# A change to a kernel

A Trainium2 kernel in raw Bass. Each change is traced through the code before it is run; then its result is given, and at the end why.

## The inputs

From the reference program:

~~~python
D_MODEL = 1024
BATCH = 1
SEQ = 512
DEPTH = 2
N_MIXERS = 2
N_ATTN_LAYERS = (DEPTH + 1) // 2
N_RWKV_LAYERS = DEPTH // 2
HEAD_DIM = 64
N_HEADS = D_MODEL // HEAD_DIM
N_META = 16
BLOCK = 128
D_FF = ((-(-8 * D_MODEL // 3)) + 255) // 256 * 256
DECAY_LORA = max(32, int(round(1.8 * D_MODEL ** 0.5 / 32)) * 32)
AAA_LORA = max(32, int(round(1.8 * D_MODEL ** 0.5 / 32)) * 32)
MV_LORA = max(32, int(round(1.3 * D_MODEL ** 0.5 / 32)) * 32)
GATE_LORA = max(32, int(round(0.6 * D_MODEL ** 0.8 / 32)) * 32)
RMS_EPS = 1e-6
GN_EPS = 64e-5
L2_EPS = 1e-12
kernel_name = 'hybrid_stickbreak_rwkv7_block'
_drawn_inputs = setup_inputs
def setup_inputs(seed: int = 0) -> dict:
    key = jax.random.key(seed)
    ks = jax.random.split(key, 32)
    D, H, N, F = D_MODEL, N_HEADS, HEAD_DIM, D_FF
    NA, NR = N_ATTN_LAYERS, N_RWKV_LAYERS
    def nrm(k, shape, scale):
        return jax.random.normal(k, shape, jnp.float32) * scale
    return {
        'x': nrm(ks[0], (BATCH, SEQ, D), 1.0),
        'meta_tokens': nrm(ks[1], (N_META, D), 1.0),
        'attn_norm': 1.0 + nrm(ks[2], (NA, D), 0.05),
        'w_qkv': nrm(ks[3], (NA, D, 3 * D), D ** -0.5),
        'w_o_attn': nrm(ks[4], (NA, D, D), D ** -0.5),
        'rwkv_norm': 1.0 + nrm(ks[5], (NR, D), 0.05),
        'rwkv_mu': jax.random.uniform(ks[6], (NR, 6, D), jnp.float32),
        'w_rkv': nrm(ks[7], (NR, 3, D, D), D ** -0.5),
        'w_o_rwkv': nrm(ks[8], (NR, D, D), D ** -0.5),
        'w0': jax.random.uniform(ks[9], (NR, D), jnp.float32, minval=-6.5, maxval=-1.5),
        'w1': nrm(ks[10], (NR, D, DECAY_LORA), D ** -0.5),
        'w2': nrm(ks[11], (NR, DECAY_LORA, D), DECAY_LORA ** -0.5),
        'a0': nrm(ks[12], (NR, D), 0.1),
        'a1': nrm(ks[13], (NR, D, AAA_LORA), D ** -0.5),
        'a2': nrm(ks[14], (NR, AAA_LORA, D), AAA_LORA ** -0.5),
        'v0': 1.0 + nrm(ks[15], (NR, D), 0.1),
        'v1': nrm(ks[16], (NR, D, MV_LORA), D ** -0.5),
        'v2': nrm(ks[17], (NR, MV_LORA, D), MV_LORA ** -0.5),
        'g1': nrm(ks[18], (NR, D, GATE_LORA), D ** -0.5),
        'g2': nrm(ks[19], (NR, GATE_LORA, D), GATE_LORA ** -0.5),
        'k_k': 0.85 + nrm(ks[20], (NR, D), 0.05),
        'k_a': 1.0 + nrm(ks[21], (NR, D), 0.05),
        'r_k': nrm(ks[22], (NR, H, N), 0.1),
        'ln_x_w': 1.0 + nrm(ks[23], (NR, D), 0.05),
        'ln_x_b': nrm(ks[24], (NR, D), 0.01),
        'ffn_norm': 1.0 + nrm(ks[25], (DEPTH, D), 0.05),
        'w_ffn_in': nrm(ks[26], (DEPTH, D, 2 * F), D ** -0.5),
        'w_ffn_out': nrm(ks[27], (DEPTH, F, D), F ** -0.5),
        'final_norm': 1.0 + nrm(ks[28], (D,), 0.05),
    }
def setup_inputs(seed=0):
    import zlib
    import numpy as np
    out = dict(_drawn_inputs(seed))
    spreads = {}
    factors = {'w1': 2.951,
     'w2': 2.902,
     'a0': 3.776,
     'v0': 72.452,
     'k_k': 2.712,
     'ln_x_w': 2.853,
     'ln_x_b': 8.0,
     'v1': 2.739,
     'v2': 2.753}
    for name, (base, spread) in spreads.items():
        noise = np.random.default_rng([zlib.crc32(name.encode()), seed]).standard_normal(out[name].shape)
        drawn = base * np.exp(spread * noise) if base else spread * noise
        out[name] = jnp.asarray(drawn.astype(out[name].dtype))
    for name, factor in factors.items():
        out[name] = (out[name] * factor).astype(out[name].dtype)
    return out
~~~

## The kernel

This version passes the check below. Parts that the changes do not touch are left out, as marked.

~~~python
import math
import concourse.bass as bass
from concourse import mybir
from concourse.alu_op_type import AluOpType as ALU
from contextlib import ExitStack
F32 = mybir.dt.float32
F32R = mybir.dt.float32r
BF16 = mybir.dt.bfloat16
ACT = mybir.ActivationFunctionType
ds = bass.ds
P = 128
D = 1024
T = 528
META = 16
SEQ = T - META
KT = D // P
# ... lines 17 to 20 left out
H = 16
# ... lines 22 to 26 left out
C = 64
CHUNKS = -(-T // C)
# ... lines 29 to 31 left out
W = 16
# ... lines 33 to 50 left out
def setup(nc, d, ctx):
# ... lines 52 to 54 left out
    k.sb = lambda name, shape, dt=F32: ctx.enter_context(nc.sbuf_tensor(name, shape, dt))
# ... lines 56 to 58 left out
    k.raw_base = -(-nc.sbuf_base // 32) * 32
# ... lines 60 to 88 left out
    k.inv_kept, k.turned_kept = kept("inverse_kept"), kept("inverse_turned_kept")
# ... lines 90 to 93 left out
def load_unit(k, sp, j, src, kt):
    rows, _, cols = src.shape
    sp.dma_start(k.raw[j][0:rows, 0:kt, 0:cols], src).then_inc(k.raw_loaded[j].h, 16)
# ... lines 97 to 102 left out
    def __init__(self, src, kt, bodies, fresh=False):
        self.src, self.kt, self.bodies = src, kt, bodies
# ... lines 105 to 135 left out
class Attention:
# ... lines 137 to 202 left out
    def scalar(self, act):
        k, d, b, nc = self.k, self.d, self.b, self.k.nc
        gain = vcol(k, 'attn_norm')
        for n, (name, which) in enumerate(VECTORS):
            src = d['rwkv_mu'][0] if name == 'mu' else d[name]
            if name == 'final_norm':
                src = src.rearrange("(a f) -> a f", a=1)
            if name == 'r_k':
                src = src.rearrange("a h n -> a (h n)")
# ... lines 212 to 457 left out
    def tensor(self, pe, out):
# ... lines 459 to 470 left out
        def products(i, t, c):
            j, out = i % 2, self.banks(i)[c]
            hi, lo = k.x_hi[:, t, c * HALF:c * HALF + HALF], k.x_lo[:, t, c * HALF:c * HALF + HALF]
            for n, (w, x) in enumerate(((k.w_hi[j], hi), (k.w_hi[j], lo), (k.w_lo[j], hi))):
                done = mm(out, w[:, t, :], x, start=t == 0 and n == 0, stop=t == KT - 1 and n == 2)
            if t == KT - 1:
                done.then_inc(self.half_d.h if c == 0 else k.unit_done[j].h, 1)
# ... lines 478 to 629 left out
        out.append(Gemm(columns(w_in, (0, KT), lambda i, j, half=half: j * FT + half * FHALF + i), KT, FHALF,
                        fresh=fresh and half == 0))
# ... lines 632 to 675 left out
    before = ((FIRST_PAIRS + 1) // 2, FIRST_PAIRS // 2)[pair_set(q)]
# ... lines 677 to 679 left out
    def at(name, shape, offset, dt=F32):
# ... lines 681 to 688 left out
    b.gate, up0, up1, b.acc, sq0, sq1 = (at(x, [P, T], rows + i * row) for i, x in enumerate(
        ("gate", "up0", "up1", "acc", "row_sq0", "row_sq1")))
# ... lines 691 to 717 left out
class Mlp:
# ... lines 719 to 821 left out
    def wait_units_freed(self, eng, q):
# ... lines 823 to 825 left out
        elif q == FIRST_PAIRS + 1:
            self.wait_freed(eng, self.out_unit(0, KT - 2))
            self.wait_freed(eng, self.out_unit(0, KT - 1))
    def load_pair(self, sp, q):
# ... lines 830 to 832 left out
        elif q == 1:
            self.wait_weights(sp, self.plain_unit(PLAIN - 1))
            self.wait_weights(sp, self.plain_unit(PLAIN - 1) + 1)
        else:
# ... lines 837 to 839 left out
            elif q == FIRST_PAIRS + 1:
                self.wait_weights(sp, self.out_unit(0, KT - 2))
                self.wait_weights(sp, self.out_unit(0, KT - 1))
        gate, up = self.pair_srcs[q]
        sp.dma_start(raw[:, 1:3].rearrange("p a t c -> p (a t) c"), up).then_inc(signal.h, 16)
        sp.dma_start(raw[:, 3], gate[:, 0:KQ]).then_inc(signal.h, 16)
        sp.dma_start(raw[:, 0], gate[:, KQ:KT]).then_inc(signal.h, 16)
    def load_unit(self, sp, i):
        src, kt = self.srcs[i]
        unit_load(self.k, sp, self.u0 + i, src, kt)
# ... lines 850 to 896 left out
    def keep(self, act, q, which):
        s, banks = self.s, self.b.sets[pair_set(q)].banks
        self.wait_of(act, (s.one, s.six, s.seven)[which], q)
        if which == 0:
            self.wait_units_freed(act, q)
            if q >= 2:
                self.wait_of(act, s.rows, pair_before(q), 2, 2)
        elif which == 1:
            if q >= 2:
                self.wait_of(act, s.c12, q - 2)
            else:
                act.wait_ge(s.t.h, s.t.at(4 * self.n + 4))
        elif q:
            self.wait_of(act, s.c22, q - 1)
        self.k.nc.scalar.activation((banks[2], self.b.holes[1 + q % 2], self.b.holes[3])[which], banks[0], ACT.Copy)\
            .then_inc(s.kept.h, 1)
    def silu_late(self, act, q):
        self.wait_of(act, self.s.c22, q)
        cols = self.tokens(1)
        self.k.nc.scalar.activation(self.b.gate[:, cols], self.b.gate[:, cols], ACT.Silu, scale=-1.0).then_inc(self.s.sg.h, 1)
    def silu_early(self, act, q):
        self.wait_of(act, self.s.four, q)
        self.wait_row(act, q - 1)
        self.k.nc.scalar.activation(self.b.gate[:, self.tokens(0)], self.b.sets[pair_set(q)].banks[0], ACT.Silu, scale=-1.0)\
# ... lines 921 to 937 left out
    def scalar(self, act, b):
        k, nc = self.k, self.k.nc
        for m in range(KT):
# ... lines 941 to 950 left out
            elif m == 5:
# ... lines 952 to 958 left out
        def plain_silu(c):
            self.wait_freed(act, self.plain_unit(c))
            nc.scalar.activation(b.gate[:, self.t0:T], b.gate[:, self.t0:T], ACT.Silu).then_inc(self.sg_r.h, 1)
# ... lines 962 to 982 left out
        self.keep(act, 0, 0)
        self.high_raw(act, 1)
        self.middle_high(act, 3)
        self.keep(act, 0, 1)
        self.high_sums(act, 1, 1)
        for half in range(2):
            last = self.last_pair(half)
            for q in self.pairs(half):
# ... lines 991 to 993 left out
                if not begun:
                    self.keep(act, q - 1, 2)
                    self.silu_late(act, q - 1)
                self.keep(act, q, 0)
# ... lines 998 to 1005 left out
                self.keep(act, q, 1)
# ... lines 1007 to 1010 left out
            self.keep(act, last, 2)
# ... lines 1012 to 1017 left out
            elif half == 1:
                self.next_norm(act, b)
            else:
                for m in range(KT - 2):
# ... lines 1022 to 1024 left out
                    elif m == 4:
# ... lines 1026 to 1059 left out
    def gate_late(self, dve, q):
# ... lines 1061 to 1063 left out
        self.k.nc.vector.tensor_tensor(self.b.gate[:, self.tokens(1)], self.b.sets[pair_set(q)].banks[1], self.b.holes[3],
# ... lines 1065 to 1071 left out
    def row_late(self, dve, q):
# ... lines 1073 to 1075 left out
        self.k.nc.vector.tensor_tensor(up, up, self.b.gate[:, self.tokens(1)], ALU.mult).then_inc(self.s.rows.h, 1)
    def row_early(self, dve, q):
        self.wait_of(dve, self.s.sg, q, 2, 2)
        self.wait_of(dve, self.s.two, q)
        self.k.nc.vector.tensor_tensor(self.b.up[(q + PLAIN) % 2][:, self.tokens(0)], self.b.sets[pair_set(q)].banks[2],
                                       self.b.gate[:, self.tokens(0)], ALU.mult).then_inc(self.s.rows.h, 1)
# ... lines 1082 to 1085 left out
    def input_sum(self, dve, i):
# ... lines 1087 to 1089 left out
        elif i == 1:
# ... lines 1091 to 1108 left out
    def vector(self, dve, b):
        k, nc = self.k, self.k.nc
        def accumulate(m):
# ... lines 1112 to 1115 left out
            elif m > 1:
# ... lines 1117 to 1119 left out
        def accumulate_tail(m, c=0):
# ... lines 1121 to 1124 left out
            elif m > 1:
# ... lines 1126 to 1149 left out
        def last_halves():
# ... lines 1151 to 1153 left out
            for c in range(2):
                for m in range(KT):
# ... lines 1156 to 1160 left out
                    for at, op in enumerate(ops + [''] * (4 - len(ops))):
# ... lines 1162 to 1165 left out
                        if op:
# ... lines 1167 to 1169 left out
                            elif op[0] == 'M':
# ... lines 1171 to 1173 left out
        for m in range(KT):
# ... lines 1175 to 1182 left out
            elif m == 4:
                self.second_sum(dve, 0)
                self.fourth_sum(dve, 0)
            elif m == 5:
                self.low_raw(dve, 0)
            elif m == 6:
# ... lines 1189 to 1192 left out
        def plain_gate(c):
# ... lines 1194 to 1197 left out
            nc.vector.tensor_tensor(self.cols(b.gate), self.psum(g), self.cols(k.rstd), ALU.mult).then_inc(self.freed(g), 1)
# ... lines 1199 to 1204 left out
        def plain_product(c):
# ... lines 1206 to 1208 left out
            nc.vector.tensor_tensor(up, up, b.gate[:, self.t0:T], ALU.mult).then_inc(self.prod_r.h, 1)
# ... lines 1210 to 1251 left out
        for half in range(2):
# ... lines 1253 to 1288 left out
            for m in range(KT):
# ... lines 1290 to 1294 left out
                elif half == 0 and m == 3:
                    self.second_sum(dve, FIRST_PAIRS)
                    self.fourth_sum(dve, FIRST_PAIRS)
                elif half == 0 and m == 4:
                    self.low_raw(dve, FIRST_PAIRS)
                elif half == 0 and m == 6:
# ... lines 1301 to 1425 left out
    def pair_product(self, pe, q, bank, w_hi, w_lo, x, start):
        out = self.b.sets[pair_set(q)].banks[bank]
        for t in range(KQ):
            for n, (w, x_part) in enumerate(((w_hi, x[0]), (w_hi, x[1]), (w_lo, x[0]))):
# ... lines 1430 to 1441 left out
    def product_one(self, pe, q):
# ... lines 1443 to 1448 left out
        elif q >= 2:
# ... lines 1450 to 1483 left out
    def tensor(self, pe, b):
# ... lines 1485 to 1490 left out
        def products(i, rows, x_hi, x_lo, count):
            for c in range(len(self.spans)):
                for t in rows:
                    done = self.part(pe, i, t, x_hi, x_lo, count, c)
            return done
        self.first.finish(pe, self)
        for m in range(3, KT):
            u = begin(m)
            products(m, range(KT), b.o_hi, b.o_lo, KT).then_inc(k.unit_done[u % 2].h, 1)
        def row_sums():
            pe.wait_ge(self.acc_r.h, KT)
            for c, (at, size) in enumerate(self.spans):
                done = nc.tensor.matmul(k.psx[:, c, 0:size], k.ones[:], b.acc[:, at:at + size], start=True, stop=True)
            done.then_inc(self.sum_r.h, 1)
        for i in range(KT, KT + 2 * PLAIN):
# ... lines 1506 to 1517 left out
            else:
                products(i, range(KT), b.x_hi, b.x_lo, KT).then_inc(k.unit_done[u % 2].h, 1)
        for half in range(2):
# ... lines 1521 to 1531 left out
            for m in range(2 * KT if halved else KT):
# ... lines 1533 to 1535 left out
                if m == 0:
# ... lines 1537 to 1539 left out
                    for c in spans:
                        for t in range(FHALF - 1):
# ... lines 1542 to 1546 left out
                            elif c == 0 and t == 5:
# ... lines 1548 to 1563 left out
    def part(self, pe, i, t, x_hi, x_lo, count, c):
# ... lines 1565 to 1568 left out
        for n, (w, x) in enumerate(((w_hi, hi), (w_hi, lo), (w_lo, hi))):
# ... lines 1570 to 1579 left out
def mlp_last(k, wo, stages, output, r):
    b = mlp_memory(k, 1, r, SEQ // 2)
    b.o_hi, b.o_lo = k.x_hi, k.x_lo
    b.diag = k.nc.alloc_sbuf_tensor_at("diag", [P, KT, P], F32, offset=r.base)
# ... lines 1584 to 1589 left out
def build_program(nc, d, out):
    with ExitStack() as ctx:
# ... lines 1592 to 1603 left out
        chunks = chunk_stage(k, r, lora['g2'], lora['wo'])
        output = Output(k, r, chunks)
        last = mlp_last(k, lora['wo'], g_ffn[1], output, r)
        with nc.Block() as block:
            @block.sync
            def _(sp):
# ... lines 1610 to 1612 left out
                chunks.sync(sp)
# ... lines 1614 to 1616 left out
            def _(act):
# ... lines 1618 to 1620 left out
                chunks.scalar(act)
# ... lines 1622 to 1624 left out
            def _(dve):
# ... lines 1626 to 1628 left out
                chunks.vector(dve)
# ... lines 1630 to 1632 left out
            def _(pool):
# ... lines 1634 to 1636 left out
                chunks.gpsimd(pool)
                last.gpsimd(pool, last.b)
            @block.tensor
            def _(pe):
# ... lines 1641 to 1643 left out
                chunks.tensor(pe)
# ... lines 1645 to 1667 left out
class Area:
    def __init__(self, nc, at, end):
        self.nc, self.at, self.end = nc, at, end
    def tile(self, name, shape, dt=F32):
# ... lines 1672 to 1677 left out
        return self.nc.alloc_sbuf_tensor_at(name, shape, dt, offset=at)
# ... lines 1679 to 1685 left out
class Front:
    def __init__(self, k, d, r, mus, lora, u0):
# ... lines 1688 to 1692 left out
        self.small_srcs = [lora[name].src(0, 0) for name in ('v', 'w')]
        self.widths = [LORA[name][2] for name in ('v', 'w')]
        self.narrow = {A1: LORA['a'][2], G1 + 1: G_REST}
        for second, name in ((V2, 'v'), (W2, 'w'), (A2, 'a')):
            self.srcs[second] = lora[name].src(0, 1)
        self.srcs[A1] = lora['a'].src(0, 0)
        for j in range(2):
            self.srcs[G1 + j] = lora['g1'].src(0, j)
        for units, name in ((V_UNITS, 'v_big'), (K_UNITS, 'k'), (R_UNITS, 'r')):
            for m, i in enumerate(units):
                self.srcs[i] = lora[name].src(m // 2, m % 2)
# ... lines 1704 to 1711 left out
    def small_sync(self, sp):
        for n, src in enumerate(self.small_srcs):
            sp.dma_start(self.r.small_raw[n][:], src).then_inc(self.small_in.h, 16)
# ... lines 1715 to 1728 left out
    def src(self, i, j):
# ... lines 1730 to 1846 left out
    def scalar(self, act):
# ... lines 1848 to 1884 left out
        def square(m):
            if m >= 2:
                act.wait_ge(self.sums_d.h, m - 1)
            self.wait_freed(act, K_UNITS[m] if m else W2)
            nc.scalar.activation(r.sq[m % 2][:].rearrange("p (a b) -> p a b", a=2), real(r.kk_in, m), ACT.Square,
                                 scale=vcol(k, 'k_k')(m))
            nc.scalar.activation(r.sq_hi[m % 2][:].rearrange("p (a b) -> p a b", a=2), real(r.kk_in, m), ACT.Square,
                                 scale=vcol(k, 'k_k')(m)).then_inc(self.sq_r.h, 1)
# ... lines 1893 to 1953 left out
        square(0)
# ... lines 1955 to 1962 left out
        square(1)
        self.weights_hi(act, 16)
        gate_hidden(0)
        square(2)
# ... lines 1967 to 1969 left out
        square(3)
# ... lines 1971 to 1973 left out
        square(4)
# ... lines 1975 to 1977 left out
        square(5)
# ... lines 1979 to 1981 left out
        square(6)
# ... lines 1983 to 1987 left out
        square(7)
# ... lines 1989 to 2245 left out
    def tensor(self, pe, second_sums):
# ... lines 2247 to 2252 left out
        def row_products(i, n, c, beside=None, each=3):
# ... lines 2254 to 2256 left out
            for a, (w, x) in enumerate(((k.w_hi[j], hi), (k.w_hi[j], lo), (k.w_lo[j], hi))):
# ... lines 2258 to 2304 left out
        def small_row(which, n, c):
# ... lines 2306 to 2308 left out
            for a, (w, x) in enumerate(((w_hi, hi), (w_hi, lo), (w_lo, hi))):
# ... lines 2310 to 2313 left out
        def head_sums(*ms):
            for m in ms:
# ... lines 2316 to 2318 left out
                for half in range(2):
                    for a, x in enumerate((r.sq_hi, r.sq_lo)):
# ... lines 2321 to 2324 left out
        def spread(*ms):
            for m in ms:
# ... lines 2327 to 2329 left out
                elif m >= 2:
# ... lines 2331 to 2395 left out
def chunk_masks(k, ch, pool):
# ... lines 2397 to 2402 left out
    for hp in range(2):
# ... lines 2404 to 2406 left out
        view = ch.cross[rows, :].rearrange("p (g w) -> p g w", w=W)
        steps.append((view, ALU.is_ge, 0.0, 0, [[-2 * W, C // (2 * W)], [0, W]], 1))
        steps.append((view, ALU.is_ge, 0.0, W - 1, [[2 * W, C // (2 * W)], [0, W]], -1))
# ... lines 2410 to 2418 left out
LANES, BLOCK, LANE = H * C // W, W * W, W * C + W
# ... lines 2420 to 2423 left out
def chunk_stage(k, r, g2, wo):
    nc = k.nc
    with ExitStack() as tmp:
        below, spent, above = Area(nc, k.low_base, k.w_base), Area(nc, k.w_base, k.high_base), Area(nc, r.first_end, r.kept)
        def sb(name, shape, dt=F32):
            return (below if name in BELOW else spent if name in SPENT else above).tile(name, shape, dt)
        ch = r.ch
        ch.state = sb("state", [P, KT, C])
        bkt = [sb(f"bkt{q}", [P, KT, 2, C]) for q in range(2)]
        uv, arm = ([sb(f"{n}{q}", [P, H, C]) for q in range(2)] for n in ("uv", "arm"))
        xt, av, xs = ([sb(f"{n}{q}", [P, KT, C]) for q in range(2)] for n in ("xt", "av", "xs"))
        w_end = [sb(f"w_end{q}", [P, KT, 1]) for q in range(2)]
# ... lines 2436 to 2443 stand in the diff
        (wend_r, lps, low_r, tb_d, bkt_r, tv_d, uvv_r, quad, arm_r, av_d, av_r, xt_r, xs_r, t_d, t_r, quarter_r, dx_d, w_d,
         wt_r, u_d, u_r, y_d, y_r, s_d, s_step, state_r, settled, zero_r, low_out, lane_in, lane_step,
         inv_r, inv_out, inv_in, bk_r) = (
# ... lines 2447 to 2465 left out
        bk_raw = k.nc.alloc_sbuf_tensor_at("bk_late", [P, 2, KT, 2, C], F32, offset=k.raw_base + 4 * KT * C)
# ... lines 2467 to 2469 left out
        def by_lanes(t):
            return t.rearrange("h (b f) -> (h b) f", b=C // W)[:, 0:W * C].rearrange("l (i c) -> l i c", c=C)[:, :, 0:W]
# ... lines 2472 to 2474 left out
            return slice(C * half, C * half + C)
        def square(t):
# ... lines 2477 to 2482 stand in the diff
            for c in range(CHUNKS):
                step(c, c + 1, c % 2, c + 1 < CHUNKS)
        res_in, g_in, g_split, gate_d, gate_r = (
            k.sem(n) for n in ("res_in", "g2_in", "g2_split", "gate_done", "gate_out"))
# ... lines 2487 to 2493 left out
        def sync(sp):
            def keep_low(n):
                sp.wait_ge(low_r.h, n + 1)
                if n >= 2:
                    sp.wait_ge(lane_in.h, 16 * (n - 1))
                for half in range(2):
                    sp.dma_start(by_heads(k.low_kept[n % 2], half), low[n % 3][half_rows(half), :, :]).then_inc(low_out.h, 16)
            def fetch_lanes(n):
                sp.wait_ge(low_out.h, 32 * (n + 1))
                if n >= 2:
                    sp.wait_ge(inv_r.h, 2 * (n - 2) + 1)
                sp.dma_start(square(lane_low[n % 2]), by_lanes(k.low_kept[n % 2])).then_inc(lane_in.h, 16)
# ... lines 2506 to 2512 stand in the diff
                sp.wait_ge(inv_out.h, 32 * (n + 1))
                if n >= 2:
                    sp.wait_ge(u_d.h, n - 1)
                for half in range(2):
                    sp.dma_start(xt[n % 2][half_rows(half), :, :], by_heads(k.turned_kept, half)).then_inc(inv_in.h, 16)
                    sp.dma_start(xs[n % 2][across(half_rows(half)), :, :], by_heads(k.inv_kept, half)).then_inc(inv_in.h, 16)
            keep_low(0)
            sp.wait_ge(zero_r.h, 1)
            rest = (C // W) * LANE * H // P - KT * C
            for t in (k.inv_kept, k.turned_kept):
# ... lines 2523 to 2526 left out
            fetch_lanes(0)
            keep_low(1)
            fetch_lanes(1)
            sp.wait_ge(scaled_v.h, 1)
            sp.dma_start(r.g_raw[:, 0, :, :], g2.src(0, 0)).then_inc(g_in.h, 16)
            for at in range(0, P, G_REST):
# ... lines 2533 to 2543 stand in the diff
            sp.wait_ge(gate_d.h, KT)
            sp.dma_start(k.res[:], k.res_kept).then_inc(res_in.h, 16)
            sp.wait_ge(res_in.h, 16)
        def scalar(act):
            def decays(n):
                wait_scaled(act, n - 1)
                if n > 1:
                    nc.scalar.activation(bk[(n - 1) % 3][:, :, 0, :], chunk(r.kk_in, n - 1), ACT.Copy).then_inc(bk_r.h, 1)
                nc.scalar.activation(ch.w_ext[:, :, 1:C + 1], chunk(r.gs, n), ACT.Exp, scale=DECAY)
                nc.scalar.activation(ch.w_inv[:], chunk(r.gs, n), ACT.Exp, scale=-DECAY).then_inc(exps.h, 1)
            def lower(n):
                act.wait_ge(lps.h, n + 1)
                nc.scalar.activation(low[n % 3][:], l_ps, ACT.Copy).then_inc(low_r.h, 1)
# ... lines 2557 to 2568 left out
            def gate_out(c):
                act.wait_ge(gate_d.h, c + 1)
                nc.scalar.activation(chunk(r.gs, c), gate_ps.rearrange("p (m c) -> p m c", c=C), ACT.Copy)\
                    .then_inc(gate_r.h, 1)
# ... lines 2573 to 2575 left out
            def step(c, n, q, prep):
                p = 1 - q
                if c + 3 < CHUNKS and c:
# ... lines 2579 to 2585 stand in the diff
                    nc.scalar.activation(bk[(CHUNKS - 1) % 3][:, :, 0, :], chunk(r.kk_in, CHUNKS - 1), ACT.Copy).then_inc(bk_r.h, 1)
                if prep:
                    values_turned(n, p)
# ... lines 2589 to 2596 stand in the diff
                    end_decay(n, p)
                if not prep:
                    act.wait_ge(dx_d.h, level_count(c, 1))
                    for j in range(2):
                        unit_hi(k, act, u0 + j, KT)
                if c:
# ... lines 2603 to 2615 stand in the diff
            keys_turned(0, 0)
            decays(2)
            lower(1)
            values_turned(0, 0)
            end_decay(0, 0)
# ... lines 2621 to 2628 stand in the diff
                pool.wait_ge(exps.h, n + 1)
                if n >= 3:
                    pool.wait_ge(quad.h, 2 * (n - 2))
                nc.gpsimd.tensor_tensor(bk[n % 3][:, :, 1, :], chunk(r.aa, n), ch.w_inv[:], ALU.mult)
                nc.gpsimd.tensor_tensor(chunk(r.kk_in, n), chunk(r.kk_in, n), ch.w_inv[:], ALU.mult).then_inc(scaled_p.h, 1)
            pool.wait_ge(scaled_v.h, 1)
# ... lines 2635 to 2649 stand in the diff
        def vector(dve):
            def products(n):
                dve.wait_ge(exps.h, n + 1)
                nc.vector.tensor_tensor(chunk(r.xn, n), chunk(r.xn, n), ch.w_ext[:, :, 0:C], ALU.mult)
                nc.vector.tensor_tensor(chunk(r.rr, n), chunk(r.rr, n), ch.w_ext[:, :, 1:C + 1], ALU.mult)\
                    .then_inc(scaled_v.h, 1)
            stepped = [0]
            def lane_done(op):
                op.then_inc(lane_step.h, 1)
# ... lines 2659 to 2665 stand in the diff
                x22, out = blocks(x, w, w, w), blocks(x, w, w, 0)
                parts = m.rearrange("l (g i j c) -> l g i j c", g=many, i=w, j=w)
                sums = t.rearrange("l (g c j) -> l g c j", g=many, c=w)
                def rows_by(a):
                    return a.rearrange("l i (o c) -> l i o c", o=1).broadcast_to([LANES, w, w, w])
                def cols_by(a):
                    return a.rearrange("l c (o j) -> l o j c", o=1).broadcast_to([LANES, w, w, w])
                for g in range(many):
# ... lines 2674 to 2676 left out
                for g in range(many):
                    last = nc.vector.tensor_tensor(parts[:, g], rows_by(x22[:, g]), cols_by(sums[:, g]), ALU.mult)
                lane_done(last)
# ... lines 2680 to 2690 stand in the diff
                low21, out = blocks(l, 2, 2, 0), blocks(x, 2, 2, 0)
                x10, x32 = blocks(x, 2, 0, 0)[:, :, 1, 0:1], blocks(x, 2, 2, 2)[:, :, 1, 0:1]
                part = t[:, 0:8].rearrange("l (g i) -> l g i", i=2)
                nc.vector.tensor_scalar(out[:, :, :, 1], low21[:, :, :, 1], -1.0, None, ALU.mult)
                lane_done(nc.vector.tensor_tensor(part, low21[:, :, :, 1], x10.broadcast_to([LANES, 4, 2]), ALU.mult))
                lane_done(nc.vector.scalar_tensor_tensor(out[:, :, :, 0], low21[:, :, :, 0], -1.0, part, ALU.mult, ALU.subtract))
                lane_done(nc.vector.tensor_tensor(part, out[:, :, 0, :], x32.broadcast_to([LANES, 4, 2]), ALU.mult))
                lane_done(nc.vector.tensor_tensor(out[:, :, 1, :], out[:, :, 1, :], part, ALU.add))
                lane_done(block_products(n, 4))
# ... lines 2700 to 2706 stand in the diff
                nc.vector.tensor_tensor(block_cols_of_pairs(turned, W, 1), t_ps.rearrange("p m (g w) -> p m g w", w=W),
                                        mask.broadcast_to([P, KT, HC // W, W]), ALU.mult).then_inc(t_r.h, 1)
            def next_xt(n, p, e):
                dve.wait_ge(dx_d.h, level_count(n, e))
                if e == 1:
                    for rows in (slice(0, HC), slice(C, C + HC)):
                        part = xt[p][rows, :, HC:C]
                        last = nc.vector.tensor_tensor(part, part, dt_ps[rows, :, :], ALU.subtract)
                    last.then_inc(xt_r.h, 1)
                else:
                    part = block_cols_of_pairs(xt[p][:], W, 1)
                    nc.vector.tensor_tensor(part, part, dt_ps.rearrange("p m (g w) -> p m g w", w=W),
                                            ALU.subtract).then_inc(xt_r.h, 1)
            def next_xs(n, p):
                nc.vector.tensor_tensor(xs[p][:, :, 0:W], xs[p][:, :, 0:W], dx_ps[:, :, 0:W], ALU.subtract)\
                    .then_inc(xs_r.h, 1)
# ... lines 2723 to 2739 left out
            def grow(q, c):
                dve.wait_ge(s_d.h, c + 1)
                nc.vector.tensor_tensor(ch.state[:], ch.state[:], s_ps, ALU.add).then_inc(s_step.h, 1)
                dve.wait_ge(s_step.h, c + 1)
                dve.wait_ge(wend_r.h, c + 1)
                nc.vector.tensor_tensor(ch.state[:], ch.state[:], w_end[q][:].broadcast_to([P, KT, C]),
                                        ALU.mult).then_inc(state_r.h, 1)
            def step(c, n, q, prep):
                p = 1 - q
                dve.wait_ge(av_r.h, c + 1)
                if c:
                    dve.wait_ge(w_d.h, c)
                    nc.vector.scalar_tensor_tensor(wt[:], wy_ps, -1.0, av[q][:], ALU.mult, ALU.subtract)\
# ... lines 2753 to 2771 stand in the diff
                    grow(q, c)
                if prep:
                    keys(n, 0)
# ... lines 2775 to 2777 left out
                    next_xt(n, p, 1)
                if c + 4 < CHUNKS:
                    products(c + 4)
# ... lines 2781 to 2795 stand in the diff
            def settle():
                pe.sem_inc(settled.h, 1)
            def keep(count):
                for i in range(count):
                    mm(k.psg[:, 0, HALF_BANK:2 * HALF_BANK], r.ghid_hi[:, 0, 0:P],
                       r.ghid_hi[:, 0, HALF_BANK:2 * HALF_BANK], start=True, stop=True)
            def l_products(n):
                wait_scaled(pe, n)
                if n > 3:
                    pe.wait_ge(quarter_r.h, n - 3)
                if n:
                    pe.wait_ge(low_r.h, n)
                settle()
                for h, m, rows in heads:
                    last = mm(l_ps[rows, m, :], r.xn[rows, m, n * C:n * C + C], bk[n % 3][rows, m, 1, :],
                              start=True, stop=True)
                last.then_inc(lps.h, 1)
# ... lines 2813 to 2851 left out
            def times_x(n, p, e):
                if e == 0:
                    pe.wait_ge(inv_in.h, 64 * (n + 2))
                    pe.wait_ge(low_r.h, min(n + 3, CHUNKS))
# ... lines 2856 to 2859 left out
                for h, m, rows in heads:
                    to = across(rows)
                    if e:
                        last = mm(t_ps[to.start:to.start + HC, m, :], low[n % 3][rows, m, 0:HC], xt[p][rows, m, HC:C],
                                  start=True, stop=True)
                    else:
                        last = mm(t_ps[to, m, :].rearrange("p (g w) -> p g w", w=W), low[n % 3][rows, m, :],
                                  block_cols(xt[p][rows, m, :], W, 1), start=True, stop=True)
                last.then_inc(t_d.h, 1)
            def x_times(n, p, e):
# ... lines 2870 to 2875 left out
                for m in range(KT):
                    for h, _, rows in heads[2 * m:2 * m + 2]:
# ... lines 2878 to 2881 left out
                        else:
                            last = mm(dt_ps[rows, m, :].rearrange("p (g w) -> p g w", w=W), xs[p][at_x, m, :],
                                      block_cols(turned[at_x, m, :], W, 1), start=True, stop=True)
                    if e == 0:
                        for h, _, rows in heads[2 * m:2 * m + 2]:
                            at_x = across(rows)
                            last = mm(dx_ps[at_x, m, 0:W], turned[at_x, m, :], xs[p][at_x, m, 0:W], start=True, stop=True)
# ... lines 2889 to 2926 left out
            def gate(m):
                if m == 0:
                    pe.wait_ge(g_split.h, 2)
                for a, (w, x) in enumerate(((r.g_hi[:, 0], r.ghid_hi[:, 0]), (r.g_hi[:, 0], r.ghid_lo), (r.g_lo, r.ghid_hi[:, 0]))):
                    mm(gate_ps, w[:, m, :], x[:, META:T], start=a == 0, stop=False, skip_group_check=True)
                mm(gate_ps, r.g_hi[:, 1, m, :], r.ghid_hi[:, 1, META:T], start=False, stop=True,
                   skip_group_check=True).then_inc(gate_d.h, 1)
            def step(c, n, q, prep):
                p = 1 - q
                if c == 0:
# ... lines 2937 to 2946 stand in the diff
                else:
                    if c + 3 < CHUNKS:
                        l_products(c + 3)
                    if prep:
                        turn_bk(n)
                    chain_w(c, q)
                    if prep:
# ... lines 2954 to 2957 left out
                    if prep:
# ... lines 2959 to 2961 left out
                    chain_y(c, q)
                if prep:
# ... lines 2964 to 2971 stand in the diff
            l_products(0)
            turn_bk(0)
# ... lines 2974 to 2988 stand in the diff
        stage.sync = sync
        stage.scalar = scalar
# ... lines 2991 to 2994 left out
def rwkv_arrays(k):
    names = ('r', 'k', 'v', 'w', 'a', 'g')
    r = State()
    r.mus = {n: vcol(k, 'mu', i) for i, n in enumerate(names)}
# ... lines 2999 to 3021 left out
    r.sq_hi, r.sq_lo = ([k.nc.alloc_sbuf_tensor_at(f"kk_sq_{n}{q}", [P, T], F32R, offset=at) for q, at in enumerate(bases)]
                        for n, bases in (("hi", (hid_base, n_base)), ("lo", (r.sq_base, r.sq_base + 4 * T))))
    r.n_split = k.nc.alloc_sbuf_tensor_at("key_norm_split", [2 * HALVES, T], F32R, offset=r.sq_base)
    r.put_base = area.at
    area.tile("put_place", [2 * HALVES, KT, P])
    r.put_raw = k.nc.alloc_sbuf_tensor_at("put_raw", [2 * HALVES, KT, P], F32, offset=k.w_base - 4 * KT * P - 32)
    r.put = k.nc.alloc_sbuf_tensor_at("put", [2 * HALVES, KT, P], F32R, offset=-(-r.put_base // 32) * 32)
    r.pick_raw = k.nc.alloc_sbuf_tensor_at("pick_raw", [P, KT, 2 * HALVES], F32, offset=k.pick_base)
# ... lines 3030 to 3032 left out
    r.ghid_hi = k.nc.alloc_sbuf_tensor_at("ghid_hi", [P, 2, T], F32R, offset=-(-kept.at // 32) * 32)
    r.hid_s = kept.tile("hid_s", [P, T], F32R)
    r.ghid_lo = k.nc.alloc_sbuf_tensor_at("ghid_lo", [P, T], F32R, offset=r.kept)[:]
# ... lines 3036 to 3038 left out
    r.small_hi = [k.nc.alloc_sbuf_tensor_at(f"{n}1_hi", [P, KT, P], F32R, offset=at) for n, at in (("v", r.base), ("w", r.kept))]
    r.small_lo = [k.nc.alloc_sbuf_tensor_at(f"{n}1_lo", [P, KT, P], F32R, offset=at)
                  for n, at in (("v", r.base + unit), ("w", r.sq_base))]
    r.pick = k.pick
    r.center = k.nc.alloc_sbuf_tensor_at("center", [P, P], F32, offset=k.pick_base)[:]
    r.g_raw = k.nc.alloc_sbuf_tensor_at("g2_raw", [P, 2, KT, P], F32, offset=k.res_base)
    r.g_lo = k.nc.alloc_sbuf_tensor_at("g2_lo", [P, KT, P], F32R, offset=k.res_base)
    r.g_hi = k.nc.alloc_sbuf_tensor_at("g2_hi", [P, 2, KT, P], F32R, offset=k.res_base + 8 * KT * P)
    r.b_hi = k.nc.alloc_sbuf_tensor_at("x_b_hi", [P, KT, T], F32R, offset=k.res_base)
    r.b_lo = [k.nc.alloc_sbuf_tensor_at(f"x_b_lo{n}", [P, KT, TP], F32R, offset=r.base + 2 * n * 4 * KT * TP) for n in range(2)]
# ... lines 3049 to 3052 left out
class Output:
    def __init__(self, k, r, chunks):
        self.k, self.r, self.chunks = k, r, chunks
# ... lines 3056 to 3064 left out
    def gate(self, m):
        return self.r.gs[:, :, m * C:m * C + C]
# ... lines 3067 to 3088 left out
    def vector(self, dve):
# ... lines 3090 to 3096 left out
        def finish(m):
# ... lines 3098 to 3105 left out
            nc.vector.tensor_tensor(self.fin[q].rearrange("p (m c) -> p m c", c=C),
                                    self.u[q].rearrange("p (m c) -> p m c", c=C), self.gate(m), ALU.mult)\
# ... lines 3108 to 3112 left out
        dve.wait_ge(self.chunks.quad.h, 2 * CHUNKS)
# ... lines 3114 to 3136 left out
    def tensor(self, pe, out):
# ... lines 3138 to 3153 left out
        def rows(m):
            pe.wait_ge(self.xl_r.h, m + 1)
            for i in range(2):
                if m == 0:
                    out.wait_weights(pe, i)
# ... lines 3159 to 3165 stand in the diff
            if m < KT - 1:
                head_sums(m + 1)
            if lag <= m < KT - 1:
# ... lines 3169 to 3187 left out
~~~

## The check

Each version is built for the chip and then run in the instruction-level simulator with its race detector on. The run must end, and the outputs must be finite and agree with the reference within bounds. A version can fail by a data race, a semaphore race, a deadlock, NaN or inf, wrong values, a read of memory that it has not written, or a refusal by the build. The simulator fills memory that was never written with NaN and refuses most reads of bytes that still belong to an earlier tile.

## Change 1, to the kernel above

~~~diff
--- before.py
+++ after.py
@@ -2436,8 +2436,10 @@
         akm, wt = sb("akm", [P, H, C]), sb("wt", [P, KT, C])
         low = [sb(f"low{n}", [P, KT, C]) for n in range(3)]
         quarter = sb("quarter", [P, KT, HC])
-        lane_low = [sb(f"lane_low{q}", [LANES, BLOCK + 10 * W]) for q in range(2)]
-        lane_x, lane_xt = sb("lane_x", [LANES, BLOCK + 10 * W]), sb("lane_xt", [LANES, BLOCK])
+        lane_low = [sb(f"lane_low{q}", [LANES, BLOCK + 6 * W]) for q in range(2)]
+        lane_x = [sb(f"lane_x{q}", [LANES, BLOCK + 6 * W]) for q in range(2)]
+        lane_xt = [sb("lane_xt0", [LANES, BLOCK]), k.nc.alloc_sbuf_tensor_at("lane_xt1", [LANES, BLOCK], F32,
+                                                                           offset=k.raw_base + 4 * 5 * KT * C)]
         lane_m, lane_t = sb("lane_products", [LANES, W // 2, W // 2, W // 2]), sb("lane_sums", [LANES, W // 2, W // 2])
         turned = k.raw[0][:, 0:KT * C // P, :].rearrange("p a (b c) -> p (a b) c", c=C)
         exps, scaled_v, scaled_p = ch.exps, ch.scaled_v, ch.scaled_p
@@ -2477,6 +2479,8 @@
             return t[:, 0:BLOCK].rearrange("l (i j) -> l i j", j=W)
         def blocks(t, w, row, col):
             size, start = 2 * w * (W + 1), row * W + col
+            if 2 * w == W:
+                return t[:, start:start + w * W].rearrange("l (g i j) -> l g i j", g=1, j=W)[:, :, :, 0:w]
             parts = t[:, start:start + W // (2 * w) * size].rearrange("l (g s) -> l g s", s=size)[:, :, 0:w * W]
             return parts.rearrange("l g (i j) -> l g i j", j=W)[:, :, :, 0:w]
         def steps(eng, step):
@@ -2506,7 +2510,7 @@
             def keep_inverse(n):
                 if n:
                     sp.wait_ge(inv_in.h, 64 * (n + 1))
-                for j, (to, src) in enumerate(((k.inv_kept, square(lane_x)), (k.turned_kept, square(lane_xt)))):
+                for j, (to, src) in enumerate(((k.inv_kept, square(lane_x[n % 2])), (k.turned_kept, square(lane_xt[n % 2])))):
                     sp.wait_ge(inv_r.h, 2 * n + j + 1)
                     sp.dma_start(by_lanes(to), src).then_inc(inv_out.h, 16)
             def fetch_inverse(n):
@@ -2533,11 +2537,14 @@
                 sp.dma_start(r.g_raw[at:at + G_REST, 1, :, :], g2.src(0, 1)).then_inc(g_in.h, 16)
             sp.wait_ge(inv_in.h, 64)
             for n in range(CHUNKS):
+                if 1 < n < CHUNKS - 1:
+                    keep_low(n + 1)
+                    fetch_lanes(n + 1)
                 keep_inverse(n)
                 fetch_inverse(n)
-                if 1 <= n < CHUNKS - 1:
-                    keep_low(n + 1)
-                    fetch_lanes(n + 1)
+                if n == 1:
+                    keep_low(2)
+                    fetch_lanes(2)
             sp.wait_ge(quad.h, 2 * CHUNKS)
             for j in range(2):
                 unit_load(k, sp, u0 + j, wo.src(0, j), KT)
@@ -2579,7 +2586,7 @@
                     lower(c + 3)
                 if prep:
                     keys_turned(n, p)
-                if c + 4 < CHUNKS:
+                if 0 < c < CHUNKS - 4:
                     decays(c + 4)
                 if c + 4 == CHUNKS:
                     act.wait_ge(scaled_p.h, CHUNKS)
@@ -2589,8 +2596,6 @@
                 act.wait_ge(u_d.h, c + 1)
                 nc.scalar.activation(uv[q][C:P, :, :], u_ps[C:P].rearrange("p b (m c) -> p (b m) c", c=C),
                                      ACT.Copy).then_inc(u_r.h, 1)
-                if c == 0:
-                    lower(3)
                 if prep:
                     if c > 0:
                         act.wait_ge(state_r.h, c)
@@ -2603,13 +2608,13 @@
                     act.wait_ge(y_d.h, c)
                     nc.scalar.activation(chunk(r.xn, c), wy_ps, ACT.Copy).then_inc(y_r.h, 1)
                 if c == 0:
-                    gate_out(0)
+                    lower(3)
+                    decays(4)
                 if prep:
                     act.wait_ge(t_d.h, level_count(n, 1))
                     nc.scalar.activation(quarter[:], t_ps, ACT.Copy).then_inc(quarter_r.h, 1)
-                if prep and c:
+                if prep:
                     gate_out(c)
-                if prep:
                     av_out(n, p)
             decays(1)
             lower(0)
@@ -2621,8 +2626,8 @@
             av_out(0, 0)
             act.wait_ge(g_in.h, (1 + P // G_REST) * 16)
             nc.scalar.activation(r.g_hi[:], r.g_raw[:], ACT.Copy).then_inc(g_split.h, 1)
+            lower(2)
             decays(3)
-            lower(2)
             steps(act, step)
         def gpsimd(pool):
             def products(n):
@@ -2635,15 +2640,17 @@
             front_evicted(pool)
             nc.gpsimd.memset(xt[0][:], 0.0).then_inc(zero_r.h, 1)
             products(1)
-            nc.gpsimd.memset(lane_x[:], 0.0).then_inc(zero_r.h, 1)
-            pool.wait_ge(zero_r.h, 2)
-            nc.gpsimd.memset(lane_x[:, 0:W * (W + 1)].rearrange("l (i s) -> l i s", s=W + 1)[:, :, 0:1], 1.0)\
-                .then_inc(zero_r.h, 1)
+            for t in lane_x:
+                nc.gpsimd.memset(t[:], 0.0).then_inc(zero_r.h, 1)
+            pool.wait_ge(zero_r.h, 3)
+            for t in lane_x:
+                nc.gpsimd.memset(t[:, 0:W * (W + 1)].rearrange("l (i s) -> l i s", s=W + 1)[:, :, 0:1], 1.0)\
+                    .then_inc(zero_r.h, 1)
             nc.gpsimd.memset(ch.state[:], 0.0).then_inc(zero_r.h, 1)
             nc.gpsimd.memset(turned, 0.0).then_inc(zero_r.h, 1)
             products(2)
             nc.gpsimd.tensor_scalar(r.center, k.heads[:], -1.0 / HD, None, ALU.mult).then_inc(zero_r.h, 1)
-            pool.wait_ge(zero_r.h, 6)
+            pool.wait_ge(zero_r.h, 8)
             nc.gpsimd.tensor_tensor(r.center, r.center, k.ident[:], ALU.add).then_inc(zero_r.h, 1)
             for n in range(3, CHUNKS):
                 products(n)
@@ -2659,7 +2666,7 @@
                 stepped[0] += 1
                 dve.wait_ge(lane_step.h, stepped[0])
             def block_products(n, w):
-                x, many = lane_x, W // (2 * w)
+                x, many = lane_x[n % 2], W // (2 * w)
                 m = lane_m[:].rearrange("l a b c -> l (a b c)")[:, 0:many * w ** 3]
                 t = lane_t[:].rearrange("l a b -> l (a b)")[:, 0:many * w * w]
                 low21, x11 = blocks(lane_low[n % 2], w, w, 0), blocks(x, w, 0, 0)
@@ -2680,11 +2687,11 @@
                 return nc.vector.tensor_reduce(out=out, in_=parts, op=ALU.add, axis=mybir.AxisListType.X, negate=True)
             def small_blocks(n):
                 if n == 0:
-                    dve.wait_ge(zero_r.h, 5)
-                else:
-                    dve.wait_ge(inv_out.h, 32 * n)
+                    dve.wait_ge(zero_r.h, 7)
+                elif n > 1:
+                    dve.wait_ge(inv_out.h, 32 * (n - 1))
                 dve.wait_ge(lane_in.h, 16 * (n + 1))
-                l, x = lane_low[n % 2], lane_x
+                l, x = lane_low[n % 2], lane_x[n % 2]
                 t = lane_t[:].rearrange("l a b -> l (a b)")
                 pair, x_pair = blocks(l, 1, 1, 0), blocks(x, 1, 1, 0)
                 lane_done(nc.vector.tensor_scalar(x_pair[:, :, :, 0], pair[:, :, :, 0], -1.0, None, ALU.mult))
@@ -2700,7 +2707,7 @@
             def last_blocks(n):
                 block_products(n, 8).then_inc(inv_r.h, 1)
                 dve.wait_ge(inv_r.h, 2 * n + 1)
-                nc.vector.tensor_copy(square(lane_xt), square(lane_x).rearrange("l i j -> l j i")).then_inc(inv_r.h, 1)
+                nc.vector.tensor_copy(square(lane_xt[n % 2]), square(lane_x[n % 2]).rearrange("l i j -> l j i")).then_inc(inv_r.h, 1)
             def next_t(n):
                 dve.wait_ge(t_d.h, level_count(n, 0))
                 mask = ch.cross[:].rearrange("p (o g w) -> p o g w", o=1, w=W)
@@ -2753,19 +2760,24 @@
                         .then_inc(wt_r.h, 1)
                 else:
                     nc.vector.tensor_scalar(wt[:], av[q][:], -1.0, None, ALU.mult).then_inc(wt_r.h, 1)
+                    grow(q, c)
+                    products(3)
                     dve.wait_ge(g_split.h, 1)
                     nc.vector.tensor_tensor(r.g_lo[:], r.g_raw[:, 0], r.g_hi[:, 0].bitcast(F32), ALU.subtract)
                     nc.vector.tensor_tensor(r.g_hi[C:P, 1], r.g_raw[C:P, 1], r.g_hi[C:P, 1].bitcast(F32),
                                             ALU.subtract).then_inc(g_split.h, 1)
-                    grow(q, c)
                 if not prep:
                     for j in range(2):
                         unit_lo(k, dve, u0 + j, KT)
                 if prep:
                     next_t(n)
+                if c == 0:
+                    next_xt(n, p, 0)
+                    next_xs(n, p)
+                    small_blocks(2)
                 if c + 2 < CHUNKS:
                     last_blocks(c + 2)
-                if prep:
+                if prep and c:
                     next_xt(n, p, 0)
                     next_xs(n, p)
                 if prep and c:
@@ -2781,15 +2793,13 @@
                 if c + 3 < CHUNKS:
                     small_blocks(c + 3)
             products(1)
+            small_blocks(0)
+            last_blocks(0)
             keys(0, 0)
             keys(0, 1)
-            small_blocks(0)
-            last_blocks(0)
-            products(2)
             small_blocks(1)
             last_blocks(1)
-            products(3)
-            small_blocks(2)
+            products(2)
             steps(dve, step)
         def tensor(pe):
             mm = nc.tensor.matmul
@@ -2937,10 +2947,9 @@
                     turn_bk(n)
                     turn_v(n)
                     chain_u(c, q)
-                    l_products(3)
                     chain_s(c, q)
                     quads(n, 0)
-                    gate(c)
+                    l_products(3)
                     keep(8)
                     times_x(n, p, 0)
                     x_times(n, p, 0)
@@ -2964,8 +2973,7 @@
                     times_x(n, p, 1)
                     quads(n, 1)
                     x_times(n, p, 1)
-                    if c:
-                        gate(c)
+                    gate(c)
                     a_v(n, p)
             pe.wait_ge(k.pads.h, 16)
             front_evicted(pe)
@@ -2974,15 +2982,12 @@
             keep(8)
             l_products(1)
             turn_v(0)
-            keep(8)
             quads(0, 0)
-            keep(8)
+            keep(44)
             quads(0, 1)
-            keep(8)
             a_v(0, 0)
-            keep(32)
+            keep(36)
             l_products(2)
-            keep(24)
             steps(pe, step)
         stage = State()
         stage.y_r, stage.quad, stage.zero_r = y_r, quad, zero_r
@@ -3159,7 +3164,7 @@
                 out.out_part(pe, i, m)
         lag = 2
         pe.wait_ge(self.chunks.y_r.h, CHUNKS - 1)
-        pe.wait_ge(self.chunks.zero_r.h, 7)
+        pe.wait_ge(self.chunks.zero_r.h, 9)
         head_sums(0)
         for m in range(KT):
             variance(m)
~~~

### Trace

1. Hunks in order:
- Lane tiles: `lane_low` pads 10W→6W, `lane_x` and `lane_xt` become pairs, `lane_xt1` sits at `raw_base + 4*5*KT*C`.
- `blocks`: special case for 2w == W.
- Sync: `keep_inverse` alternates buffers; `keep_low/fetch_lanes(n+1)` go before `keep_inverse(n)` for n = 2..7.
- ACT: step 0 does `lower(3)`, `decays(4)` late; `gate_out(0)` moves; `lower(2)` precedes `decays(3)`.
- Pool: two zero memsets and two diagonal memsets; `zero_r` thresholds change.
- DVE: `small_blocks` waits, buffer indices, step 0 order, prologue order.
- PE: `l_products(3)` after `quads(1,0)`; `gate(0)` after `x_times(1,1)`; `keep` counts.
- Output: `zero_r` 7→9.

2. Do the smaller lane tiles contain every slice? The width is 256 + 96 = 352 floats. For w=1 the greatest start is 16 with span 8·34 = 272, ending at 288. For w=2 it is 34 + 272 = 306; for w=4, 68 + 272 = 340. For w=8 the old form would end at 136 + 272 = 408, but the new branch takes `start:start + w * W`, 136..264, giving [l,1,8,16] and then 8 columns. All are inside 352.

3. Where does `lane_xt1` land? The offset is 10240 B and the size 256·4 = 1024 B, so 10240..11264. `bk_late` starts at 2048 and holds 2·8·2·64 floats = 8192 B, ending at 10240. `load_unit` loads kt up to FHALF = 11 (F = 2816) into `k.raw[j]`; two units of 11·128·4 = 5632 B would be 11264, an exact fit, though the declaration is left out. The `turned` view ends at 2048. The closing `unit_load` into raw follows `quad >= 2*CHUNKS`, and the xt1 reads end in sync's `inv_out` wait. No visible overlap. The regular areas grow by 1664−1504 = 160 floats, 640 B. The `BELOW` and `SPENT` lists are left out, so the placement of `lane_x0` and `lane_xt0` and the area total cannot be formed.

4. `zero_r` by hand: xt 1, lane_x 2 and 3, wait 3, diagonals 4 and 5, state 6, turned 7, center 8, wait 8, center add 9. `small_blocks(0)` waits for 7, which precedes Pool `products(2)`; Pool needs only `exps >= 2` from `decays(1)` to get there. Output waits for 9. Both lane_x buffers are initialised before DVE touches either, since `small_blocks(1)` follows in DVE order.

5. Can a lane buffer be overwritten while its DMA reads it? `small_blocks(2)` writes lane_x[0] after `inv_out >= 32`, meaning `keep_inverse(0)`. Those of `keep_inverse(1)` are issued only after `inv_in >= 128`, which follows `inv_out >= 32`. For n=3 the wait is 64, for n=8 it is 224, each covering n−2. `lane_xt[n % 2]` is written later in the same order. `fetch_lanes(n)` writes lane_low after `inv_r >= 2*(n-2)+1`, the last reader.

6. Does the prologue stall? DVE now does products(1), small/last(0), keys, small/last(1), products(2). `small_blocks(1)` needs `lower(1)`, which needs `l_products(1)`, `scaled_v >= 2` and `low_r >= 1`; all are earlier. `l_products(2)` needs scaled 3, from DVE products(2), which depends on no later PE work. ACT `lower(2)` then `decays(3)` follow it.

7. Step 0: DVE runs `grow(0)`, which needs `s_d >= 1` and `wend_r >= 1`. PE reaches chain_s(0) before `l_products(3)`, and ACT reaches `u_r` before `lower(3)`. DVE products(3) needs `exps >= 4` from decays(3), already issued. Pool products(3) needs `quad >= 2`, from quads(0,0) and quads(0,1). Then l_products(3), `lower(3)`, and `times_x(1)`, which waits `low_r >= min(4, 9)`. ACT reaches `lower(3)` without needing t. `decays(4)` needs scaled 4, available, and comes before the `t_d` wait. DVE's later products(4) gets `exps >= 5`. No cycle. `decays(4)` writes bk[0] slot 0; its readers are finished because Pool's products(3) waited for quad 2.

8. Does the earlier sync fetch deadlock? At sync n=2, `keep_low(3)` needs lower(3) from step 0, which needs inverse 1 at most. At n=3, `keep_low(4)` needs lower(4) at the start of step 1, with `quarter_r >= 1` from step 0. Generally lower(n+1) belongs to step n−2, which needs inverse n−1, already fetched. At n=7, `keep_low(8)` needs step 5; `fetch_inverse(6)` needed `u_d >= 5`, chain_u(4). At n=8 no fetch occurs. Indices 3..8 are each fetched once.

9. Is `lane_in` now ambiguous? Before, `keep_inverse(n)` proved fetch n complete before fetch n+1. Now fetch 4 is issued after inverse 2, and sync does not itself wait for `lane_in >= 64`; whether DVE's small_blocks(3) wait could be met by mixed increments is a doubt. The Trainium skill, "DMA: Bandwidth & Descriptors", says completion is not FIFO and warns of two in-flight DMAs sharing a semaphore. Yet the prologue of the passing version has exactly this form: fetch_lanes(0) and fetch_lanes(1) with DVE's wait for 16 unordered against the second. That evidences that the detector accepts this form. In between lie low_out, inv_out and u_d round trips, so real overlap is remote. It remains a risk, not a certain fault.

10. low buffers: `lower(3)` overwrites low[0]; the DMA reading it led to `lane_in >= 16` on DVE, then products(2), then ACT's scaled wait in decays(3). `lower(5)` overwrites low[2]: small_blocks(2) precedes products(4), hence l_products(4). DRAM `low_kept[(n+1)%2]` is protected by `lane_in >= 16*n`.

11. PSUM: `l_products(3)` follows `scaled_v >= 4`, hence grow(0), so s_ps is no longer being read. `gate(0)` now stands where gates 1..7 stand, and `gate_out(0)` stands before `av_out` as theirs do; eight gates give `gate_d` 8. `gate(0)` still waits `g_split >= 2`, raised by DVE before next_t(1). Bank assignments are left out; PSUM, per the Trainium skill's PSUM page, collides by bank and quadrant, so that stays a small residual risk.

12. Weighing: slices, initial values, alternation and progress all close. The riskiest new access is the write of lane_x[0] in `small_blocks(2)`, closed by `dve.wait_ge(inv_out.h, 32 * (n - 1))`. Residual risks are the shared `lane_in`, then the unseen area total. A pass is forecast.

Verdict before the run: it passes the check (chance of passing: 76 in 100).

### Result

The version passed the check. It also gave the right result on a Trainium2 chip.

## Why change 1 passed

A near version deadlocked:

~~~text
DeadlockException: Deadlock detected!
simulate(): machine quiescent with 41 timeline(s) still parked — deadlock:
  Core 0: DVE waits for PE, PE waits for ACT, ACT waits for DVE.
  Core 0: DVE is stuck at I-5354 (TensorTensor, kernel.py:2748): c_s_done (Sem213) is 0 and must be >
~~~

From that version to this one:

~~~diff
--- before.py
+++ after.py
@@ -2587,5 +2587,5 @@
                 if prep:
                     keys_turned(n, p)
-                if c + 4 < CHUNKS:
+                if 0 < c < CHUNKS - 4:
                     decays(c + 4)
                 if c + 4 == CHUNKS:
@@ -2610,4 +2610,5 @@
                 if c == 0:
                     lower(3)
+                    decays(4)
                 if prep:
                     act.wait_ge(t_d.h, level_count(n, 1))
~~~

The easiest place to break was the position of `decays(4)` on ACT.

This change moves DVE's `products(3)` out of the prologue and behind `grow(q, c)` in step 0. `grow(0)` waits on `s_d`, which PE raises in `chain_s(0)`. That product likely needs ACT's copy of u, signalled by `u_r`; the body of `chain_s` is left out. `decays(4)` begins with `wait_scaled(act, n - 1)`, so it needs scaling 3, which includes DVE's `products(3)`.

The near version ran `decays(4)` near the top of step 0, before the `u_r` copy. Its message shows the ring: DVE waits for PE with `c_s_done` at 0, PE waits for ACT, ACT waits for DVE. The stuck TensorTensor is the state add in `grow`: counting the printed lines puts it at 2748 of the near version, and it stands behind the wait on `s_d`.

Here `if 0 < c < CHUNKS - 4:` skips the early call. `decays(4)` follows `lower(3)`, and so follows the `u_r` copy. PE can finish `chain_s(0)`, DVE runs `grow(0)` and `products(3)`, and ACT's wait is met.

The old kernel could call it early because `products(3)` preceded `steps(dve, step)`. The rule comes from the code and the message: an engine must not wait for work that sits behind its own later signal.

The trace in hindsight. Step 7 decided it: it put `u_r` before `lower(3)`, `grow(0)` before `products(3)`, and found the scaled count of 4, that is `products(3)`, available to `decays(4)`. It did not say that the early place would close a ring.

Step 4 is false in "Pool needs only exps >= 2 from decays(1)": `pool.wait_ge(scaled_v.h, 1)` and `front_evicted(pool)` also stand in front.

Steps 3, 7 and 11 rested partly on left-out declarations, `wait_scaled` and bank assignments. Step 9's view of the detector was an inference.

The pass settles the area total and the bank doubt for the checker. The chip gave the right result, but one right result does not prove that the shared `lane_in` increments can never mix.

To carry over. When an operation on one engine moves behind a wait on another, list every wait on that operation's signal and check that none stands ahead of the work which releases the new wait.
